# A change to a kernel

A Trainium2 kernel in raw Bass. Each change is traced through the code before it is run; then its result is given, and at the end why.

## The inputs

From the reference program:

~~~python
D_MODEL = 1024
BATCH = 1
SEQ = 512
DEPTH = 2
N_MIXERS = 2
N_SUBLAYERS = 3
ATTN_HEADS = 8
ATTN_HEAD_DIM = D_MODEL // (2 * ATTN_HEADS)
ATTN_V_DIM = 2 * ATTN_HEAD_DIM
Q_BLOCK = 128
NUM_BUCKETS = 32
MAX_DISTANCE = 128
HGRN_EXPAND = 128
HGRN_HEADS = D_MODEL // HGRN_EXPAND
HGRN_FORGET_DIM = HGRN_HEADS * HGRN_EXPAND
HGRN_HEAD_V = D_MODEL // HGRN_HEADS
HGRN_CHUNK = 64
D_FF = 2816
N_ATTN_LAYERS = (DEPTH + 1) // 2
N_HGRN_LAYERS = DEPTH // 2
EPS = 1e-6
DEPTH_2 = 1
GLA_HEADS = 4
GLA_DK = 48
GLA_DV = 96
GLA_GATE_RANK = 16
GLA_GATE_NORM = 16.0
GLA_CHUNK = 64
DSA_HEADS = 6
DSA_DH = 64
IDX_HEADS = 4
IDX_DIM = 32
TOPK_MAX = 256
QUERY_BLOCK = 128
POOL_GROUPS = 4
POOL_GC = 64
POOL_WINDOWS = (2, 4, 8, 16)
REL_BUCKETS = 32
REL_MAX_DIST = 128
GLA_W = GLA_HEADS * GLA_DV
DSA_W = DSA_HEADS * DSA_DH
POOL_W = POOL_GROUPS * POOL_GC
D_MIX = GLA_W + DSA_W + POOL_W
IN_COLS = sum(IN_SIZES)
_drawn_inputs = setup_inputs
def setup_inputs(seed=0):
    out = dict(first_inputs(seed))
    for name, value in second_inputs(seed + 1).items():
        if name != "x":
            out[name + "_2"] = value
    return out
def setup_inputs(seed=0):
    import zlib
    import numpy as np
    out = dict(_drawn_inputs(seed))
    spreads = {}
    factors = {'norm_g': 4.046,
     'attn_q_gain': 8.0,
     'attn_k_gain': 8.0,
     'attn_subln_gain': 8.0,
     'hgrn_out_gain': 25.08,
     'gla_gate_b_2': 18.137,
     'gla_norm_g_2': 22.685,
     'rel_bias_2': 64.0,
     'pool_scale_2': 18.654,
     'norm_g_2': 3.616,
     'gla_gate_w2_2': 3.954}
    for name, (base, spread) in spreads.items():
        noise = np.random.default_rng([zlib.crc32(name.encode()), seed]).standard_normal(out[name].shape)
        drawn = base * np.exp(spread * noise) if base else spread * noise
        out[name] = jnp.asarray(drawn.astype(out[name].dtype))
    for name, factor in factors.items():
        out[name] = (out[name] * factor).astype(out[name].dtype)
    return out
~~~

## The kernel

This version passes the check below. Parts that the changes do not touch are left out, as marked.

~~~python
from contextlib import ExitStack
import concourse.bass as bass
from concourse import mybir
P = 128
T = 512
D = 1024
KD = D // P
TT = T // P
FF = 2816
KF = FF // P
KH = KF // 2
SLOT = KH * P
EPS = 1e-6
HEADS = 8
HD = 64
LEVELS = 7
GH, GK, GV = 4, 48, 96
DH = 6
# ... lines 19 to 21 left out
NEG = -1.0e30
# ... lines 23 to 27 left out
AX_X = mybir.AxisListType.X
# ... lines 29 to 68 left out
        self.eng, self.own, self.count, self.last, self.i, self.per = eng, own, {}, None, None, {}
    def __call__(self, ins, sem=None):
        sem = sem or self.own
        ins.then_inc(sem, 1)
        self.count[sem.name] = self.count.get(sem.name, 0) + 1
        self.last = sem
# ... lines 75 to 79 left out
    def settle(self):
        if self.last is not None:
            self.eng.wait_ge(self.last, self.value(self.last))
# ... lines 83 to 96 left out
def program(nc, x, c, ada_w, ada_b, norm_g, ffn_w_in, ffn_w_down, attn_w_qkv, attn_w_o, attn_q_gain,
# ... lines 98 to 101 left out
    with ctx:
        def sb(name, shape, dt=F32, where=ctx):
            return where.enter_context(nc.sbuf_tensor(name, shape, dt))
        def sem(name):
            return ctx.enter_context(nc.semaphore(name))
        xT = sb("xT", [P, KD, T])
# ... lines 108 to 112 left out
        ada = sb("ada", [P, 4, D])
        ada_sum = sb("ada_sum", [P, D])
        ident = sb("ident", [P, P])
        ones = sb("ones", [P, P])
        halves = sb("halves", [P, P])
        rows = sb("rows", [P, 2, P])
        cols = sb("cols", [P, 2, P])
        mod = sb("mod", [P, 18 * KD])
        cact = sb("cact", [P, KD])
        scale_col = sb("scale_col", [P, KD])
        gate_col = sb("gate_col", [P, KD])
        small = sb("small", [P, 64])
        sumsq = sb("sumsq", [P, T])
        sq = sb("sq", [P, T])
        rstd = sb("rstd", [P, T])
        lnt = sb("lnt", [P, T])
        tmp = sb("tmp", [P, 4, T])
        eight = sb("eight", [P, 8])
        gend = sb("gend", [P, 2, 8])
        ph = ExitStack()
        g_hi = sb("g_hi", [P, KF, T], F32R, ph)
        g_lo = sb("g_lo", [P, KF, T], F32R, ph)
# ... lines 135 to 143 stand in the diff
        ak = sb("ak", [P, 2, T], F32, ph)
        av = sb("av", [P, 2, T], F32, ph)
        avT = sb("avT", [P, T], F32, ph)
# ... lines 147 to 155 left out
        ph = ExitStack()
# ... lines 157 to 160 left out
        hv = sb("hv", [P, TT, D], F32, ph)
# ... lines 162 to 171 left out
        ph = ExitStack()
# ... lines 173 to 177 left out
        toep2 = sb("toep2", [P, DH, T], F32, ph)
        z["gq"], z["gk"] = toep2[:, 0:2, :], toep2[:, 2:4, :]
        gst = toep2[:, 4:6, :].rearrange("p a n -> p (a n)")[:, 0:8 * GV].rearrange("p (c v) -> p c v", v=GV)
        chosen = sb("chosen", [P, TT, T], F32, ph)
        s2 = sb("s2", [P, 3, 1, T], F32, ph)
        spare = ada[:, :, :].rearrange("p a (b n) -> p (a b) n", n=T)
        work, at2 = spare[:, 0:6, :], spare[:, 6:8, :]
        o2 = ada_sum[:, :].rearrange("p (a n) -> p a n", n=T)
# ... lines 186 to 191 left out
        y8_hi = sb("y8_hi", [P, T], F32R, ph)
        y8_lo = sb("y8_lo", [P, T], F32R, ph)
        ph.close()
# ... lines 195 to 202 stand in the diff
        ada_used = sem("ada_used")
        ada_done = sem("ada_done")
# ... lines 205 to 210 stand in the diff
        x_ready = sem("x_ready")
        sq_ready = sem("sq_ready")
        sum_ready = sem("sum_ready")
        rms_ps = sem("rms_ps")
# ... lines 215 to 222 left out
        cact_ready = sem("cact_ready")
        act_own = sem("act_own")
        dve_own = sem("dve_own")
        pool_own = sem("pool_own")
        bias_ps = sem("bias_ps")
        bias_sb = sem("bias_sb")
        bias_out = sem("bias_out")
# ... lines 230 to 247 left out
        y_t = sem("y_t")
# ... lines 249 to 297 left out
        C_C, C_HG, C_LB, C_SUB, C_PS, C_QG, C_KG, C_GB, C_GN, C_AB = 64, 72, 80, 88, 89, 91, 92, 93, 95, 96
        L_EPS, L_ONE, L_NLAM, L_ZERO = 0, 1, 2, 3
        eps_c, one_c, nlam_c = small[:, 0:1], small[:, 1:2], small[:, 2:3]
        lb_c, lb1_c = small[:, 8:16], small[:, 16:24]
        subg_c = small[:, 3:4]
        qg_c = small[:, 4:5]
        bank_of = [0, 0]
        ada_v = ada_w.rearrange("l (k p) n -> l k p n", p=P)
# ... lines 306 to 312 left out
        block = ctx.enter_context(nc.Block())
        def plus(i, per, base):
            return base if i is None else i * per + base
# ... lines 316 to 322 stand in the diff
                if m >= FIRST["OUT"]:
                    total += 2
                elif m >= FIRST["P2"]:
                    total += len(SECOND[m - FIRST["P2"]][2])
                else:
                    total += 1
# ... lines 329 to 339 stand in the diff
                    load_ada(pool, q0, kk, q0 // 9, bass.ds(plus(i, D, (q0 % 9) * D), D), i)
        def hgrn_pool(pool, line):
# ... lines 342 to 370 left out
        def bias_tiles(act, dst, m, heads):
            src = bass.AP(tensor=bias_dram, offset=m * 8 * P * 640 + P - 1, ap=[[639, P], [P * 640, heads], [1, T]])
            act.dma_start(dst, src).then_inc(toep_in, 16)
        def split_hi(act, line, n, i=None):
# ... lines 375 to 378 left out
            act.wait_ge(landed[n % 4], plus(i, 16, base))
            if n >= 2:
                act.wait_ge(used, plus(i, 4, n - 1))
# ... lines 382 to 386 left out
        def split_lo(dve, line, n, i=None):
# ... lines 388 to 390 left out
            dve.wait_ge(hi_ready, plus(i, 4, n + 1))
# ... lines 392 to 399 left out
        def residual_dve(dve, line, n, j, i=None):
            jj = plus(i, 2, j)
            dve.wait_ge(used, plus(i, 4, n + 1))
# ... lines 403 to 407 left out
            dve.wait_ge(sq_ready, line.value(x_ready))
            line(nc.vector.tensor_tensor(sumsq[:, :], sumsq[:, :], sq[:, :], ALU.add), sum_ready)
        def residual_act(act, line, count, j, i=None):
            jj = plus(i, 2, j)
            act.wait_ge(x_ready, plus(i, 2, count))
            xj = xT[:, bass.ds(jj, 1), :].rearrange("p a n -> p (a n)") if i is not None else xT[:, j, :]
            line(nc.scalar.activation(sq[:, :], xj, ACT.Square), sq_ready)
        def product(pe, n, out_ap, xs, i=None, waits=None, rows_of=None):
            pe.wait_ge(lo_ready, plus(i, 4, n + 1))
# ... lines 417 to 455 left out
        def norm_pe(pe, m):
            pe.wait_ge(sum_ready, KD * (m + 1))
            nc.tensor.matmul(B[5][:, :], ones[:, :], sumsq[:, :], start=True, stop=True).then_inc(rms_ps, 1)
        def norm_act(act, line, m, after):
            nc.scalar.preload_act_table_set("natural_log_exp_and_others")
            act.wait_ge(rms_ps, m + 1)
            line(nc.scalar.activation(lnt[:, :], B[5][:, :], ACT.Ln, bias=eps_c, scale=1.0 / D))
            line.settle()
            line(nc.scalar.activation(rstd[:, :], lnt[:, :], ACT.Exp, scale=-0.5), rstd_ready)
            if after:
                nc.scalar.preload_act_table(after)
            if m == 7:
                return
            for j in range(KD):
                act.wait_ge(t_ready, KD * m + j + 1)
                shift = mod[:, 24 * m + j:24 * m + j + 1] if m < 6 else small[:, 7:8]
                line(nc.scalar.activation(h_hi[:, j, :], tmp[:, j % 4, :], ACT.Identity, bias=shift), hhi_ready)
# ... lines 473 to 480 stand in the diff
                line(nc.vector.tensor_copy(scale_col[:, :], cols[:, 0, 8 * m:8 * m + 8]))
                line(nc.vector.memset(gate_col[:, :], 1.0))
            dve.wait_ge(rms_ps, m + 1)
            line(nc.vector.memset(sumsq[:, :], 0.0))
# ... lines 485 to 488 left out
            def lower(j):
                dve.wait_ge(hhi_ready, KD * m + j + 1)
                shift = mod[:, 24 * m + j:24 * m + j + 1] if m < 6 else small[:, 7:8]
                line(nc.vector.scalar_tensor_tensor(out=h_lo[:, j, :], in0=tmp[:, j % 4, :], scalar=shift,
                                                    in1=h_hi[:, j, :].bitcast(F32), op0=ALU.add,
                                                    op1=ALU.subtract), h_ready)
            for j in range(KD):
                if j >= 4:
                    dve.wait_ge(h_ready, KD * m + j - 3)
                line(nc.vector.scalar_tensor_tensor(out=tmp[:, j % 4, :], in0=xT[:, j, :],
# ... lines 499 to 505 left out
        def ffn_pe(pe, name, fidx, q0, parts):
            n0 = FIRST[name]
            hb = KD * NORM_OF[name]
            def up(n, i, m, with_ada):
                for s in range(2):
                    pe.wait_ge(g_ready, plus(i, 2, 1 + KF * fidx + 2 * m + s))
                    for b in range(2):
                        product(pe, n + 2 * s + b, B[2 * s + b][:, :], H_TILES, i,
                                (h_ready, hb + 1) if s == b == 0 else None)
                if with_ada:
                    ada_pe(pe, q0 + m, i)
            if parts:
                with pe.Fori(0, parts) as i:
                    up(n0, i, 0, True)
            with pe.Fori(0, KF // 2 - parts) as i:
                up(n0 + 4 * parts, i, parts, False)
            pe.wait_ge(g_ready, 2 + KF * (fidx + 1))
            xb = KD * RES_OF[name]
            with pe.Fori(0, KD // 2) as i:
                for s in range(2):
                    pe.wait_ge(x_ready, plus(i, 2, xb + s - 1))
                    bank = B[s][:, :]
                    for b in range(2):
                        n = n0 + UP + 2 * s + b
                        pe.wait_ge(lo_ready, plus(i, 4, n + 1))
                        for k in range(KH):
                            f = b * KH + k
                            wh, wl = w_hi[:, n % 2, k * P:(k + 1) * P], w_lo[:, n % 2, k * P:(k + 1) * P]
                            nc.tensor.matmul(bank, wh, g_hi[:, f, :], start=(f == 0), stop=False)
                            nc.tensor.matmul(bank, wh, g_lo[:, f, :], start=False, stop=False)
# ... lines 536 to 565 stand in the diff
            m = min(b, P)
            if a < m:
                line(nc.vector.tensor_tensor(mod[:, a:m], B[4][:, a:m], cols[:, 1, a:m], ALU.add))
            if b > P:
                line(nc.vector.tensor_tensor(mod[:, P:b], B[4][:, P:b], cols[:, 0, C_AB:C_AB + b - P], ALU.add))
            line.settle()
        def ffn_act(act, line, name, fidx, parts):
            n0 = FIRST[name]
            def up(n, i, m):
                for s in range(2):
                    split_hi(act, line, n + 2 * s + 1, i)
                    split_hi(act, line, n + 2 * s + 2, i)
                    f0 = KF * fidx + 2 * m + s
                    act.wait_ge(used, plus(i, 4, n + 2 * s + 2))
                    if f0:
                        act.wait_ge(gt_ready, plus(i, 2, f0))
                    line(nc.scalar.activation(sq[:, :], B[2 * s][:, :], ACT.Silu), silu_ready)
                    act.wait_ge(gt_ready, plus(i, 2, f0 + 1))
                    fi = g_hi[:, bass.ds(plus(i, 2, 2 * m + s), 1), :].rearrange("p a n -> p (a n)")
                    line(nc.scalar.activation(fi, tmp[:, s, :], ACT.Copy), ghi_ready)
            if n0 == 0:
                up(n0, None, 0)
            k = 1 if n0 == 0 else 0
            line.loop(k, KF // 2 - 1, lambda i: up(n0 + 4 * k, i, k), ((hi_ready, 4), (silu_ready, 2), (ghi_ready, 2)))
            up(n0 + 4 * (KF // 2 - 1), None, KF // 2 - 1)
            xb = KD * RES_OF[name]
            def down(n, i, m):
                for s in range(2):
                    split_hi(act, line, n + 2 * s + 1, i)
                    split_hi(act, line, n + 2 * s + 2, i)
                    residual_act(act, line, xb + 2 * m + s + 1, 2 * m + s, i)
            line.loop(0, KD // 2 - 1, lambda i: down(n0 + UP, i, 0), ((hi_ready, 4), (sq_ready, 2)))
            down(n0 + UP + 4 * (KD // 2 - 1), None, KD // 2 - 1)
        def ffn_dve(dve, line, name, fidx, q0, parts):
            n0 = FIRST[name]
            def up(n, i, m, with_ada):
                for s in range(2):
                    split_lo(dve, line, n + 2 * s + 1, i)
                    if with_ada:
                        for kk in ((0, 1, 2), (5, 6, 7))[s]:
                            ada_dve(dve, line, q0 + m, kk, i)
                    split_lo(dve, line, n + 2 * s + 2, i)
                    f0 = KF * fidx + 2 * m + s
                    dve.wait_ge(silu_ready, plus(i, 2, f0 + 1))
                    dve.wait_ge(g_ready, plus(i, 2, f0 + 2))
                    line(nc.vector.tensor_tensor(tmp[:, s, :], sq[:, :], B[2 * s + 1][:, :], ALU.mult), gt_ready)
                    if with_ada:
                        for kk in ((3, 4), ())[s]:
                            ada_dve(dve, line, q0 + m, kk, i)
                    dve.wait_ge(ghi_ready, plus(i, 2, f0 + 1))
                    f = bass.ds(plus(i, 2, 2 * m + s), 1)
                    line(nc.vector.tensor_tensor(g_lo[:, f, :].rearrange("p a n -> p (a n)"), tmp[:, s, :],
                                                 g_hi[:, f, :].rearrange("p a n -> p (a n)").bitcast(F32),
                                                 ALU.subtract), g_ready)
# ... lines 620 to 628 stand in the diff
                    split_lo(dve, line, n + 2 * s + 2, i)
                    residual_dve(dve, line, n + 2 * s + 1, 2 * m + s, i)
            line.loop(0, KD // 2 - 1, lambda i: down(n0 + UP, i, 0), ((lo_ready, 4), (x_ready, 2), (sum_ready, 2)))
            down(n0 + UP + 4 * (KD // 2 - 1), None, KD // 2 - 1)
        def back_pe(pe, name, ybase, tiles, rows_of=None, pair=None):
            xb = KD * RES_OF[name]
            for j in range(KD):
                if j >= 2:
                    pe.wait_ge(x_ready, xb + j - 1)
                if j == 0:
                    pe.wait_ge(y_ready, ybase)
                xs = [tuple(half[0:(rows_of[k] if rows_of else P)] for half in (pair or y_pair)(k)) for k in range(tiles)]
# ... lines 641 to 781 left out
        def head_out_act(act, line, m, osb, osq, pv):
            act.wait_ge(pv_done, pv)
            if m:
                act.wait_ge(o_ss, m)
                act.wait_ge(y_t, m)
            line(nc.scalar.activation(osb, B[6][:, :], ACT.Copy))
            line(nc.scalar.activation(osq, B[6][:, :], ACT.Square), o_sq)
        def head_rs_act(act, line, m, bank, ors):
            act.wait_ge(o_ss, m + 1)
            if m:
                act.wait_ge(y_t, m)
# ... lines 793 to 795 left out
        def head_hi_act(act, line, m, hi, y):
            act.wait_ge(y_t, m + 1)
            line(nc.scalar.activation(hi, y, ACT.Copy), y_hi)
        def head_out_dve(dve, line, m, osb, gain, ors, y, gate=None, y1=None):
# ... lines 800 to 824 left out
        def attention_pe(pe):
            n0 = FIRST["QKV"]
            def sums(h):
# ... lines 828 to 830 left out
                nc.tensor.matmul(B[7][:, :], ones[:, :], osq1[:, :], start=True, stop=True).then_inc(o_ss, 1)
            def aux(b):
# ... lines 833 to 835 left out
                if b % 3 < 2:
                    nc.tensor.matmul(B[2][:, :], halves[:, :], sq[:, :], start=True, stop=True).then_inc(headss, 1)
# ... lines 838 to 905 left out
        def attention_dve(dve, line):
            n0 = FIRST["QKV"]
            def norm(b):
                if b % 3 == 2:
                    return
                dst = (aq, ak)[b % 3][:, (b // 3) % 2, :]
                gain = qg_c if b % 3 == 0 else cols[:, 0, C_KG:C_KG + 1]
# ... lines 913 to 1013 left out
        def hgrn_pe(pe):
# ... lines 1015 to 1046 left out
            for h in range(HEADS):
# ... lines 1048 to 1078 left out
                nc.tensor.matmul(B[7][:, :], ones[:, :], sq[:, :], start=True, stop=True).then_inc(o_ss, 1)
# ... lines 1080 to 1114 left out
        def hgrn_dve(dve, line):
            nlev = LEVELS + 1
            dve.wait_ge(toep_in, 32)
            def dist(h, v):
# ... lines 1119 to 1122 left out
                half = 1 << v
# ... lines 1124 to 1174 left out
        def second_pool(pool, line):
# ... lines 1176 to 1193 left out
            for h in range(GH):
# ... lines 1195 to 1197 left out
                line(g.affine_select(out=am, in_=am, compare_op=ALU.is_ge, fill=0.0, base=0,
                                     pattern=[[0, TT], [1, P]], channel_multiplier=-1))
# ... lines 1200 to 1209 left out
        def y_act(act, line, m, tile, r=P):
            act.wait_ge(y_t, m + 1)
            line(nc.scalar.activation(y_pair(tile)[0][0:r], tmp[0:r, 0, :], ACT.Copy), y_hi)
        def y_dve(dve, line, m, tile, r=P):
# ... lines 1214 to 1218 left out
        def second_pe(pe):
# ... lines 1220 to 1236 left out
            for t in range(2):
# ... lines 1238 to 1263 left out
                for r in range(2):
# ... lines 1265 to 1283 left out
                    t_.matmul(B[3][:, :], ones[0:GV, :], sq[0:GV, :], start=True, stop=True).then_inc(o_ss, 1)
# ... lines 1285 to 1305 left out
        def second_act(act, line):
            s_ = nc.scalar
            n0 = FIRST["P2"]
            for b, (kind, t, _) in enumerate(SECOND):
# ... lines 1310 to 1322 left out
                else:
                    dst = z[kind][:, :] if kind in ("qi", "ki", "gz") else z[kind][:, t, :]
# ... lines 1325 to 1331 left out
            for t in range(2):
# ... lines 1333 to 1351 left out
                for r in range(2):
# ... lines 1353 to 1356 left out
                    act.wait_ge(y_t, m)
# ... lines 1358 to 1374 left out
            def out_pair(h):
# ... lines 1376 to 1378 left out
                act.wait_ge(y_t, M2 + GH + 2 + h // 2)
# ... lines 1380 to 1386 left out
        def second_dve(dve, line):
            v_ = nc.vector
# ... lines 1389 to 1409 left out
            for t in range(2):
# ... lines 1411 to 1413 left out
                line(v_.tensor_tensor(work[:, t, :], z["gk"][:, t, :], gE[:, 2, :], ALU.mult))
                line.settle()
                line(v_.tensor_tensor(z["gk"][:, t, :], z["gk"][:, t, :], gE[:, 1, :], ALU.mult), gl_q)
# ... lines 1417 to 1419 left out
                line(v_.tensor_copy(gst[:, 1, :], B[5][:, 0:GV]))
                for ch in range(1, 7):
                    line.settle()
                    line(v_.scalar_tensor_tensor(out=gst[:, ch + 1, :], in0=gst[:, ch, :],
                                                 scalar=gE[:, 0, 64 * ch + 63:64 * ch + 64],
                                                 in1=B[5 + 2 * (ch % 2)][:, (ch // 2) * GV:(ch // 2 + 1) * GV],
                                                 op0=ALU.mult, op1=ALU.add), gl_s if ch == 6 else None)
                for r in range(2):
                    h = 2 * t + r
                    m = M2 + h
# ... lines 1430 to 1439 stand in the diff
                at, src, size = 0, u, 1
                sums = []
                line.settle()
                for _ in range(2 if t == 0 else 4):
                    dst = gE[:, at % 3, :] if at < 3 else o2[:, 1, :]
                    line(v_.tensor_copy(dst[:, 0:size], src[:, 0:size]))
                    line(v_.tensor_tensor(dst[:, size:T], src[:, size:T], src[:, 0:T - size], ALU.add))
                    line.settle()
                    src, size, at = dst, 2 * size, at + 1
                    sums.append((dst, size))
                for r in range(2):
                    s_w, w = sums[-2 + r]
                    p = slice(64 * r, 64 * r + 64)
                    line(v_.scalar_tensor_tensor(out=work[p, 4 + t, 16:T], in0=s_w[p, 16:T], scalar=1.0 / w,
                                                 in1=u[p, 16:T], op0=ALU.mult, op1=ALU.subtract))
                    line(v_.tensor_tensor(work[p, 4 + t, 0:16], s_w[p, 0:16], poolc[p, t, :], ALU.mult))
# ... lines 1456 to 1467 left out
            for i in range(1, TT):
# ... lines 1469 to 1480 left out
                src = score
                for r in range(TOPK // 8):
                    line.settle()
                    line(v_.max(eight[:, :], src))
                    if r < TOPK // 8 - 1:
                        line.settle()
                        line(v_.match_replace(work[:, 5, 0:w], eight[:, :], src, -3.3e38))
                        src = work[:, 5, 0:w]
# ... lines 1489 to 1505 left out
            def gate_pair(h):
# ... lines 1507 to 1511 left out
                line(v_.tensor_tensor(tmp[:, 0, :], o2[:, (h // 2) % 2, :], z["dgate"][:, h // 2, :], ALU.mult), y_t)
# ... lines 1513 to 1515 left out
            step = rows_dve(dve, line, U2, DH, 1, ((6, gate_pair), (8, lo_pair)))
            for u in range(DH * TT + DRAIN):
                step(u)
        @block.sync
        def _(sp):
            sp.dma_start(x_rows[:, :, :], x[0].rearrange("(t p) d -> p t d", p=P)).then_inc(setup2, 16)
            def slot(n, k):
                return raw[:, n % 4, 0:k * P].rearrange("p (k n) -> p k n", n=P)
            def load(n, src, i=None, k=KD):
# ... lines 1525 to 1533 stand in the diff
                    for b in range(4):
                        col = bass.ds(plus(i, 2 * P, m * 2 * P + (b // 2) * P + (b % 2) * FF), P)
                        load(n + b, up_v[l, s, :, :, col], i)
# ... lines 1537 to 1540 left out
                if parts > k:
                    with sp.Fori(0, parts - k) as i:
                        up(n0 + 4 * k, i, k, True)
                    k = parts
                with sp.Fori(0, KF // 2 - k) as i:
                    up(n0 + 4 * k, i, k, False)
                with sp.Fori(0, KD // 2) as i:
                    for b in range(4):
                        load(n0 + UP + b, down_v[l, s, b % 2, :, :, bass.ds(plus(i, 2 * P, (b // 2) * P), P)], i, KH)
# ... lines 1550 to 1554 left out
            with sp.Fori(0, 2) as i:
                for b in range(12):
                    sp.wait_ge(lo_ready, plus(i, 12, FIRST["QKV"] + b - 3))
# ... lines 1558 to 1562 left out
            for b, (kind, j) in enumerate(HORDER):
                col = HCOL[kind] * D + j * P
# ... lines 1565 to 1568 left out
            for b, (kind, t, pieces) in enumerate(SECOND):
                n = FIRST["P2"] + b
                sp.wait_ge(lo_ready, n - 3)
                for m, (col, width, at) in enumerate(pieces):
                    sp.dma_start(slot(n, KD)[:, :, at:at + width],
                                 in2_v[0][:, :, col:col + width]).then_inc(landed[n % 4], 16)
            for j in range(KD):
                n = FIRST["OUT"] + j
                sp.wait_ge(lo_ready, n - 3)
                sp.dma_start(slot(n, 9)[0:GV, 0:GH, :],
                             w_out_2[0, 0:GH * GV, j * P:(j + 1) * P].rearrange("(k p) n -> p k n", p=GV))\
                    .then_inc(landed[n % 4], 16)
                sp.dma_start(slot(n, 9)[:, GH:9, :],
                             w_out_2[0, GH * GV:, j * P:(j + 1) * P].rearrange("(k p) n -> p k n", p=P))\
                    .then_inc(landed[n % 4], 16)
            for t in range(TT):
                sp.wait_ge(fin_sb, 2 * (t + 1))
                sp.dma_start(out[0, t * P:(t + 1) * P, :], tmp_out(t)).then_inc(out_done[t % 2], 16)
            for i in range(2):
                sp.wait_ge(out_done[i], 16 * TT // 2)
        @block.gpsimd
# ... lines 1590 to 1648 stand in the diff
            pool.wait_ge(used, FIRST["P2"])
            second_pool(pool, line)
        @block.scalar
# ... lines 1652 to 1675 stand in the diff
            back_act(act, line, "WO")
            norm_act(act, line, 2, ACT.Silu)
            ffn_act(act, line, "F1", 1, 9)
            norm_act(act, line, 3, ACT.Silu)
            ffn_act(act, line, "F2", 2, 0)
# ... lines 1681 to 1685 left out
            norm_act(act, line, 5, ACT.Silu)
            ffn_act(act, line, "F3", 3, 0)
# ... lines 1688 to 1691 left out
            for t in range(TT):
# ... lines 1693 to 1695 left out
                for hf in range(2):
                    line(s.activation(tmp[:, 2 * (t % 2) + hf, :], B[2 * (t % 2) + hf][:, :], ACT.Copy), fin_sb)
        @block.vector
# ... lines 1699 to 1723 stand in the diff
            line.settle()
            line(v.tensor_scalar(nlam_c, small[:, 56:57], LAMBDA_INIT, None, ALU.subtract))
            line(v.tensor_tensor(small[:, 48:56], small[:, 48:56], small[:, 16:24], ALU.mult))
            line.settle()
# ... lines 1728 to 1747 stand in the diff
            norm_dve(dve, line, 2)
            ffn_dve(dve, line, "F1", 1, 9, 9)
            norm_dve(dve, line, 3)
            ffn_dve(dve, line, "F2", 2, 0, 0)
# ... lines 1752 to 1756 left out
            ffn_dve(dve, line, "F3", 3, 0, 0)
# ... lines 1758 to 1761 left out
            for j in range(KD):
                line(v.scalar_tensor_tensor(out=xT[:, j, :], in0=xT[:, j, :], scalar=scale_col[:, j:j + 1],
                                            in1=rstd[:, :], op0=ALU.mult, op1=ALU.mult), fin_t)
# ... lines 1765 to 1790 stand in the diff
            norm_pe(pe, 2)
            ffn_pe(pe, "F1", 1, 9, 9)
            norm_pe(pe, 3)
            ffn_pe(pe, "F2", 2, 0, 0)
# ... lines 1795 to 1799 left out
            ffn_pe(pe, "F3", 3, 0, 0)
            norm_pe(pe, 6)
            second_pe(pe)
            back_pe(pe, "OUT", 2 * HEADS + 9, 9, [GV] * GH + [P] * 5)
# ... lines 1804 to 1821 left out
def halving_masks():
# ... lines 1823 to 1825 left out
    for v in range(7):
        half = 1 << v
# ... lines 1828 to 1858 left out
~~~

## The check

Each version is built for the chip and then run in the instruction-level simulator with its race detector on. The run must end, and the outputs must be finite and agree with the reference within bounds. A version can fail by a data race, a semaphore race, a deadlock, NaN or inf, wrong values, a read of memory that it has not written, or a refusal by the build. The simulator fills memory that was never written with NaN and refuses most reads of bytes that still belong to an earlier tile.

## Change 1, to the kernel above

~~~diff
--- before.py
+++ after.py
@@ -135,9 +135,10 @@
         ph.close()
         ph = ExitStack()
         x_rows = sb("x_rows", [P, TT, D], F32, ph)
-        bias_row = sb("bias_row", [8, 2, 640], F32, ph)
         lamb = sb("lamb", [P, 4, HD], F32, ph)
-        table = sb("table", [33, 640 + 16], F32, ph)
+        table = sb("table", [33, 768], F32, ph)
+        ada_first = sb("ada_first", [P, 16, D], F32, ph)
+        bias_row = sb("bias_row", [14, 640], F32, ph)
         ph.close()
         ph = ExitStack()
         aq = sb("aq", [P, 2, T], F32, ph)
@@ -195,8 +196,8 @@
         B = [ctx.enter_context(nc.psum_tensor(f"bank{i}", [P, T], F32)) for i in range(8)]
         bias_dram = nc.dram_tensor("bias_scratch", (2, 8, P, 640), F32)
         landed = [sem(f"landed{i}") for i in range(4)]
+        first_landed = [sem(f"first_landed{i}") for i in range(16)]
         ada_landed = [sem(f"ada_landed{i}") for i in range(4)]
-        ada_landed_sw = [sem(f"ada_landed_sw{i}") for i in range(4)]
         hi_ready = sem("hi_ready")
         lo_ready = sem("lo_ready")
         used = sem("used")
@@ -205,6 +206,11 @@
         setup = sem("setup")
         setup2 = sem("setup2")
         const_ready = sem("const_ready")
+        ident_ready = sem("ident_ready")
+        tables_in = sem("tables_in")
+        setup_sw = sem("setup_sw")
+        row_ps = sem("row_ps")
+        row_sb = sem("row_sb")
         turned = sem("turned")
         cols_ready = sem("cols_ready")
         x_turned = sem("x_turned")
@@ -316,7 +322,7 @@
         HORDER = [("q", j) for j in range(8)] + [("v", j) for j in range(8)] + \
                  [("g", j) for j in range(8)] + [("f", j) for j in range(8)]
         HCOL = {"q": 0, "f": 1, "v": 2, "g": 3}
-        FFN = (("F0", 0, 0, 3, 6), ("F1", 0, 1, 9, 9), ("F2", 1, 0, 0, 0), ("F3", 1, 1, 0, 0))
+        FFN = (("F0", 0, 0, 2, 7), ("F1", 0, 1, 9, 9), ("F2", 1, 0, 0, 0), ("F3", 1, 1, 0, 0))
         def landings(n):
             total = 0
             for m in range(n % 4, n + 1, 4):
@@ -329,11 +335,11 @@
             return 16 * total
         def tmp_out(t):
             return tmp[:, 2 * (t % 2):2 * (t % 2) + 2, :]
+        def first_tile(q, kk):
+            return ada_first[:, 8 * q + kk, :]
         def load_ada(pool, q, kk, l, col, i=None):
-            if q or kk >= 4:
-                pool.wait_ge(ada_used, plus(i, 8, 8 * q + kk - 3))
-            pool.dma_start(ada[:, kk % 4, :], ada_v[l, kk, :, col])\
-                .then_inc((ada_landed if q < 3 else ada_landed_sw)[kk % 4], 16)
+            pool.wait_ge(ada_used, plus(i, 8, 8 * (q - 1) + kk - 3 if 8 * (q - 2) + kk >= 4 else 8))
+            pool.dma_start(ada[:, kk % 4, :], ada_v[l, kk, :, col]).then_inc(ada_landed[kk % 4], 16)
         def ada_loads(pool, q0, parts):
             with pool.Fori(0, parts) as i:
                 for kk in range(8):
@@ -473,8 +479,9 @@
         def norm_dve(dve, line, m):
             if m < 6:
                 line(nc.vector.tensor_scalar(scale_col[:, :], mod[:, 24 * m + 8:24 * m + 16], 1.0, None, ALU.add))
-                line(nc.vector.tensor_scalar(gate_col[:, :], mod[:, 24 * m + 16:24 * m + 24],
-                                             1.0 if m % 3 == 1 else 0.5, None, ALU.mult))
+                if m:
+                    line(nc.vector.tensor_scalar(gate_col[:, :], mod[:, 24 * m + 16:24 * m + 24],
+                                                 1.0 if m % 3 == 1 else 0.5, None, ALU.mult))
                 line.settle()
                 line(nc.vector.tensor_tensor(scale_col[:, :], scale_col[:, :], cols[:, 0, 8 * m:8 * m + 8], ALU.mult))
             else:
@@ -536,30 +543,45 @@
                             last = nc.tensor.matmul(bank, wl, g_hi[:, f, :], start=False, stop=(f == KF - 1))
                         last.then_inc(used, 1)
         def ada_pe(pe, q, i=None):
-            pe.wait_ge(ada_used, plus(i, 8, 8 * q + 8))
+            pe.wait_ge(ada_used, plus(i, 8, 8 * q))
             for j in range(KD):
                 col = B[4][:, bass.ds(plus(i, 8, 8 * q + j), 1)] if i is not None else B[4][:, 8 * q + j:8 * q + j + 1]
-                last = nc.tensor.matmul(col, ada_total(q)[:, j * P:(j + 1) * P], ones[:, 0:1], start=True, stop=True)
+                last = nc.tensor.matmul(col, ada_sum[:, j * P:(j + 1) * P], ones[:, 0:1], start=True, stop=True)
             last.then_inc(ada_done, 1)
-        def ada_total(q):
-            return tmp[:, 0:2, :].rearrange("p a n -> p (a n)") if q == 1 else ada_sum[:, :]
+        def ada_first_pe(pe, kk):
+            pe.wait_ge(first_landed[kk], 16)
+            for half in range(2):
+                last = nc.tensor.matmul(B[6 + half][0:1, :], cact[:, kk:kk + 1],
+                                        first_tile(0, kk)[:, half * T:(half + 1) * T],
+                                        start=(kk == 0), stop=(kk == KD - 1))
+            if kk == KD - 1:
+                last.then_inc(row_ps, 1)
+        def ada_row_act(act, line):
+            act.wait_ge(row_ps, 1)
+            for half in range(2):
+                line(nc.scalar.activation(sq[0:1, :] if half else lnt[0:1, :], B[6 + half][0:1, :], ACT.Copy), row_sb)
+        def ada_row_pe(pe):
+            for j in range(KD):
+                if j % 4 == 0:
+                    pe.wait_ge(row_sb, j // 4 + 1)
+                row = (sq if j // 4 else lnt)[0:1, (j % 4) * P:(j % 4 + 1) * P]
+                last = nc.tensor.matmul(B[4][:, j:j + 1], row, ones[0:1, 0:1], start=True, stop=True)
+            last.then_inc(ada_done, 1)
         def ada_dve(dve, line, q, kk, i=None):
-            total = ada_total(q)
-            if q < 3:
-                dve.wait_ge(ada_landed[kk % 4], 16 * (2 * q + kk // 4 + 1))
+            if q == 1:
+                dve.wait_ge(first_landed[8 + kk], 16)
+                tile = first_tile(1, kk)
             else:
-                dve.wait_ge(ada_landed_sw[kk % 4], plus(i, 32, 16 * (2 * (q - 3) + kk // 4 + 1)))
+                dve.wait_ge(ada_landed[kk % 4], plus(i, 32, 16 * (2 * (q - 2) + kk // 4 + 1)))
+                tile = ada[:, kk % 4, :]
             if kk == 0:
-                if q == 2:
-                    dve.wait_ge(ada_done, 1)
-                elif q > 2:
+                if q > 1:
                     dve.wait_ge(ada_done, plus(i, 1, q))
-                line(nc.vector.tensor_scalar(total, ada[:, 0, :], cact[:, 0:1], None, ALU.mult), ada_used)
+                line(nc.vector.tensor_scalar(ada_sum[:, :], tile, cact[:, 0:1], None, ALU.mult), ada_used)
             else:
-                dve.wait_ge(ada_used, plus(i, 8, 8 * q + kk))
-                line(nc.vector.scalar_tensor_tensor(out=total, in0=ada[:, kk % 4, :],
-                                                    scalar=cact[:, kk:kk + 1], in1=total,
-                                                    op0=ALU.mult, op1=ALU.add), ada_used)
+                dve.wait_ge(ada_used, plus(i, 8, 8 * (q - 1) + kk))
+                line(nc.vector.scalar_tensor_tensor(out=ada_sum[:, :], in0=tile, scalar=cact[:, kk:kk + 1],
+                                                    in1=ada_sum[:, :], op0=ALU.mult, op1=ALU.add), ada_used)
         def ada_take(dve, line, q0, parts):
             dve.wait_ge(ada_done, q0 + parts)
             a, b = 8 * q0, 8 * (q0 + parts)
@@ -620,9 +642,13 @@
             per = ((lo_ready, 4), (gt_ready, 2), (g_ready, 2))
             line.loop(0, parts, lambda i: up(n0, i, 0, True), per + ((ada_used, 8),))
             line.loop(parts, KF // 2 - 1, lambda i: up(n0 + 4 * parts, i, parts, False), per)
+            if n0 == 0:
+                dve.wait_ge(bias_out, 16 * 14)
             up(n0 + 4 * (KF // 2 - 1), None, KF // 2 - 1, False)
             if parts:
                 ada_take(dve, line, q0, parts)
+            if n0 == 0:
+                line(nc.vector.tensor_scalar(gate_col[:, :], mod[:, 16:24], 0.5, None, ALU.mult))
             def down(n, i, m):
                 for s in range(2):
                     split_lo(dve, line, n + 2 * s + 1, i)
@@ -1430,10 +1456,10 @@
                     dve.wait_ge(o_rs, m + 1)
                     dve.wait_ge(y_ready, m)
                     gain = cols[0:GV, 0, C_GN:C_GN + 1]
-                    line(v_.scalar_tensor_tensor(out=sumsq[0:GV, :], in0=o2[0:GV, 0, :], scalar=gain,
+                    line(v_.scalar_tensor_tensor(out=lnt[0:GV, :], in0=o2[0:GV, 0, :], scalar=gain,
                                                  in1=rstd[0:GV, :], op0=ALU.mult, op1=ALU.mult))
                     line.settle()
-                    line(v_.tensor_tensor(tmp[0:GV, 0, :], sumsq[0:GV, :], z["ggate"][0:GV, h, :], ALU.mult), y_t)
+                    line(v_.tensor_tensor(tmp[0:GV, 0, :], lnt[0:GV, :], z["ggate"][0:GV, h, :], ALU.mult), y_t)
                     y_dve(dve, line, m, h, GV)
             for t in range(2):
                 u = z["pu"][:, t, :]
@@ -1525,9 +1551,10 @@
                 if n >= 4 or i is not None:
                     sp.wait_ge(lo_ready, plus(i, 4, n - 3))
                 sp.dma_start(slot(n, k), src).then_inc(landed[n % 4], 16)
-            for q in range(3):
-                for kk in range(8):
-                    load_ada(sp, q, kk, 0, slice(q * D, (q + 1) * D))
+            for kk in range(KD):
+                for q in range(2):
+                    sp.dma_start(first_tile(q, kk), ada_v[0, kk, :, q * D:(q + 1) * D])\
+                        .then_inc(first_landed[8 * q + kk], 16)
             def feed_forward(name, l, s, q0, parts):
                 n0 = FIRST[name]
                 def up(n, i, m, with_ada):
@@ -1590,59 +1617,39 @@
         def _(pool):
             line = Line(pool, pool_own)
             g = nc.gpsimd
-            line.settle()
-            line(g.memset(rows[:, :, :], 0.0))
-            line.settle()
-            line(g.memset(table[:, :], NEG))
-            line.settle()
             line(g.memset(ident[:, :], 0.0))
             line.settle()
-            line(g.memset(ones[:, :], 1.0))
-            line.settle()
-            line(g.memset(halves[:, :], 0.0))
-            line.settle()
-            line(g.memset(sumsq[:, :], 0.0))
-            line.settle()
-            line(g.memset(small[:, :], 0.0))
-            line.settle()
             line(g.affine_select(out=ident[:, :], in_=ident[:, :], compare_op=ALU.not_equal, fill=1.0, base=0,
-                                 pattern=[[-1, P]], channel_multiplier=1))
-            line.settle()
-            line(g.memset(halves[0:HD, 0:HD], 1.0))
-            line.settle()
-            line(g.memset(halves[HD:P, HD:P], 1.0))
-            line.settle()
-            line(g.memset(small[:, 0:1], EPS))
-            line.settle()
-            line(g.memset(small[:, 1:2], 1.0))
-            line.settle()
-            line(g.memset(small[:, 7:8], 0.0), const_ready)
-            line.settle()
+                                 pattern=[[-1, P]], channel_multiplier=1), ident_ready)
             r = rows[:, 0, :]
-            def small_load(dst, src):
-                pool.dma_start(dst, src).then_inc(setup, 16)
-            small_load(r[0:48, :], norm_g.rearrange("l s (k p) -> (l s k) p", p=P))
-            small_load(r[48:56, :], norm_g_2.rearrange("l (k p) -> (l k) p", p=P))
-            small_load(r[56:64, :], final_norm_g_2.rearrange("(k p) -> k p", p=P))
+            def small_load(dst, src, landed_in=setup_sw):
+                pool.dma_start(dst, src).then_inc(landed_in, 16)
+            pool.wait_ge(const_ready, 1)
             small_load(r[64:72, :], c.rearrange("b (k p) -> (b k) p", p=P))
-            small_load(r[72:80, :], hgrn_out_gain.rearrange("b (k p) -> (b k) p", p=P))
-            small_load(r[80:88, :], hgrn_lb_logits.rearrange("b (k p) -> (b k) p", p=P))
             small_load(r[88:89, :], attn_subln_gain)
             small_load(r[89:91, :], pool_scale_2.rearrange("b (k p) -> (b k) p", p=P))
             for m in range(2):
-                small_load(r[91:92, HD * m:HD * m + HD], attn_q_gain)
-                small_load(r[92:93, HD * m:HD * m + HD], attn_k_gain)
                 for t in range(2):
                     small_load(r[93 + t:94 + t, 64 * m:64 * m + GK],
                                gla_gate_b_2[:, 2 * GK * t + GK * m:2 * GK * t + GK * m + GK])
             small_load(r[95:96, 0:GV], gla_norm_g_2)
-            ada_b_rows = ada_b.rearrange("l (k p) -> (l k) p", p=P)
-            small_load(r[96:112, :], ada_b_rows[128:144, :])
-            small_load(rows[:, 1, :], ada_b_rows[0:128, :])
-            small_load(table[:, 0:640], bucket_rows)
-            small_load(table[0:32, 640:648], rel_bias)
-            small_load(table[0:32, 648:654], rel_bias_2)
-            small_load(lamb[:, :, :], attn_lambda[0].rearrange("(a r) d -> a r d", a=1).broadcast_to((P, 4, HD)))
+            small_load(r[91:92, 0:HD], attn_q_gain)
+            small_load(r[92:93, 0:HD], attn_k_gain)
+            small_load(table[:, 0:640], bucket_rows, tables_in)
+            small_load(table[0:32, 640:648], rel_bias, tables_in)
+            small_load(table[0:32, 648:654], rel_bias_2, tables_in)
+            small_load(lamb[:, :, :], attn_lambda[0].rearrange("(a r) d -> a r d", a=1).broadcast_to((P, 4, HD)),
+                       tables_in)
+            pool.wait_ge(bias_sb, 2)
+            for kk in range(4):
+                load_ada(pool, 2, kk, 0, slice(2 * D, 3 * D))
+            for h in range(14):
+                pool.dma_start(bias_dram.ap()[h // 8, h % 8:h % 8 + 1, :, :],
+                               bias_row[h:h + 1, :].rearrange("h (a n) -> h a n", a=1).broadcast_to((1, P, 640)))\
+                    .then_inc(bias_out, 16)
+                if h == 6:
+                    for kk in range(4, 8):
+                        load_ada(pool, 2, kk, 0, slice(2 * D, 3 * D))
             ada_loads(pool, 3, 6)
             ada_loads(pool, 9, 9)
             hgrn_pool(pool, line)
@@ -1652,24 +1659,40 @@
         def _(act):
             line = Line(act, act_own)
             s = nc.scalar
+            r = rows[:, 0, :]
+            def small_load(dst, src):
+                act.dma_start(dst, src).then_inc(setup, 16)
             act.wait_ge(const_ready, 1)
+            small_load(r[0:48, :], norm_g.rearrange("l s (k p) -> (l s k) p", p=P))
+            small_load(r[48:56, :], norm_g_2.rearrange("l (k p) -> (l k) p", p=P))
+            small_load(r[56:64, :], final_norm_g_2.rearrange("(k p) -> k p", p=P))
+            small_load(r[72:80, :], hgrn_out_gain.rearrange("b (k p) -> (b k) p", p=P))
+            small_load(r[80:88, :], hgrn_lb_logits.rearrange("b (k p) -> (b k) p", p=P))
+            ada_b_rows = ada_b.rearrange("l (k p) -> (l k) p", p=P)
+            small_load(r[96:112, :], ada_b_rows[128:144, :])
+            small_load(rows[:, 1, :], ada_b_rows[0:128, :])
+            small_load(r[91:92, HD:2 * HD], attn_q_gain)
+            small_load(r[92:93, HD:2 * HD], attn_k_gain)
+            nc.scalar.preload_act_table(ACT.Silu)
+            def square(j):
+                act.wait_ge(x_ready, j + 1)
+                if j:
+                    act.wait_ge(sum_ready, j)
+                line(s.activation(sq[:, :], xT[:, j, :], ACT.Square), sq_ready)
+            for j in range(4):
+                square(j)
             act.wait_ge(cols_ready, 1)
             line(s.activation(cact[:, :], cols[:, 0, C_C:C_C + 8], ACT.Silu), cact_ready)
+            for j in range(4, KD):
+                square(j)
             act.wait_ge(cols_ready, 2)
             nc.scalar.preload_act_table_set("natural_log_exp_and_others")
             line(s.activation(small[:, 44:46], small[:, 42:44], ACT.Exp), cact_ready)
             line(s.activation(small[:, 48:56], small[:, 8:16], ACT.Exp), cact_ready)
-            act.wait_ge(bias_sb, 4)
-            for m, heads in ((0, HEADS), (1, DH)):
-                act.dma_start(bias_dram.ap()[m, 0:heads, :, :],
-                              bias_row[0:heads, m:m + 1, :].broadcast_to((heads, P, 640))).then_inc(bias_out, 16)
-            for j in range(KD):
-                act.wait_ge(x_ready, j + 1)
-                line(s.activation(sq[:, :], xT[:, j, :], ACT.Square), sq_ready)
+            ada_row_act(act, line)
             split_hi(act, line, 0)
             norm_act(act, line, 0, ACT.Silu)
-            act.wait_ge(bias_out, 32)
-            ffn_act(act, line, "F0", 0, 6)
+            ffn_act(act, line, "F0", 0, 7)
             norm_act(act, line, 1, None)
             bias_tiles(act, toep1[:, :, :], 0, HEADS)
             attention_act(act, line)
@@ -1699,25 +1722,56 @@
         def _(dve):
             line = Line(dve, dve_own)
             v = nc.vector
+            line(v.memset(rows[:, :, :], 0.0))
+            line(v.memset(table[:, :], NEG))
+            line.settle()
+            line(v.memset(small[:, :], 0.0), const_ready)
+            line(v.memset(ones[:, :], 1.0))
+            line(v.memset(halves[:, :], 0.0))
+            line(v.memset(sumsq[:, :], 0.0))
+            line.settle()
+            line(v.memset(halves[0:HD, 0:HD], 1.0))
+            line(v.memset(halves[HD:P, HD:P], 1.0))
+            line(v.memset(small[:, 0:1], EPS))
+            line(v.memset(small[:, 1:2], 1.0))
+            line(v.memset(small[:, 7:8], 0.0), const_ready)
+            line.settle()
+            def take_x(j):
+                dve.wait_ge(x_turned, j + 1)
+                line(v.tensor_copy(xT[:, j, :], B[j % 4][:, :]), x_ready)
+            def add_square(j):
+                dve.wait_ge(sq_ready, j + 1)
+                line(v.tensor_tensor(sumsq[:, :], sumsq[:, :], sq[:, :], ALU.add), sum_ready)
+                line.settle()
+            for j in range(4):
+                take_x(j)
+                if j:
+                    add_square(j - 1)
             dve.wait_ge(turned, 1)
             line(v.tensor_copy(cols[:, :, :], B[7][:, 0:2 * P].rearrange("p (a n) -> p a n", n=P)), cols_ready)
-            line.settle()
-            for m in range(2):
-                line(v.tensor_tensor(lnt[:, m * HD:(m + 1) * HD], lamb[:, 2 * m, :], lamb[:, 2 * m + 1, :], ALU.mult))
-            line.settle()
-            line(v.tensor_reduce(small[:, 42:44], lnt[:, 0:2 * HD].rearrange("p (a n) -> p a n", n=HD), AX_X, ALU.add))
+            for j in range(4, KD):
+                take_x(j)
+                add_square(j - 1)
             line(v.tensor_tensor(lb_c, cols[:, 0, C_LB:C_LB + 8], cols[:, 0, C_LB:C_LB + 8], ALU.subtract))
             line(v.tensor_scalar(qg_c, cols[:, 0, C_QG:C_QG + 1], HD ** -0.5, None, ALU.mult))
             line(v.tensor_scalar(subg_c, cols[:, 0, C_SUB:C_SUB + 1], 1.0 - LAMBDA_INIT, None, ALU.mult))
             for col in (41, 46):
                 line(v.memset(small[:, col:col + 1], 0.0), g_ready)
+            dve.wait_ge(tables_in, 16 * 4)
+            for m in range(2):
+                line(v.tensor_tensor(lnt[:, m * HD:(m + 1) * HD], lamb[:, 2 * m, :], lamb[:, 2 * m + 1, :], ALU.mult))
+            line.settle()
+            line(v.tensor_reduce(small[:, 42:44], lnt[:, 0:2 * HD].rearrange("p (a n) -> p a n", n=HD), AX_X, ALU.add))
             line.settle()
             line(v.memset(small[:, 47:48], 0.0), cols_ready)
-            for m, heads in ((0, HEADS), (1, DH)):
-                dve.wait_ge(bias_ps, 2 * m + 1)
-                line(v.tensor_copy(bias_row[0:heads, m, 0:T], B[0 + m][0:heads, :]), bias_sb)
-                dve.wait_ge(bias_ps, 2 * m + 2)
-                line(v.tensor_copy(bias_row[0:heads, m, T:640], B[2 + m][0:heads, 0:P]), bias_sb)
+            add_square(KD - 1)
+            dve.wait_ge(bias_ps, 1)
+            line(v.tensor_copy(bias_row[:, 0:T], B[4][0:14, :]), bias_sb)
+            dve.wait_ge(bias_ps, 2)
+            line(v.tensor_copy(bias_row[:, T:640], B[5][0:14, 0:P]), bias_sb)
+            dve.wait_ge(cact_ready, 1)
+            for kk in range(3):
+                ada_dve(dve, line, 1, kk)
             dve.wait_ge(cact_ready, 3)
             line(v.tensor_tensor(small[:, 56:57], small[:, 45:46], small[:, 44:45], ALU.subtract))
             line(v.reciprocal(small[:, 16:24], small[:, 48:56]))
@@ -1728,20 +1782,12 @@
             line(v.tensor_tensor(lb_c, small[:, 48:56], small[:, 48:56], ALU.subtract))
             line.settle()
             line(v.tensor_scalar(lb1_c, lb_c, -1.0, 1.0, ALU.mult, ALU.add))
-            for j in range(KD):
-                dve.wait_ge(x_turned, j + 1)
-                line(v.tensor_copy(xT[:, j, :], B[j % 4][:, :]), x_ready)
-                ada_dve(dve, line, 0, j)
-                dve.wait_ge(sq_ready, j + 1)
-                line(v.tensor_tensor(sumsq[:, :], sumsq[:, :], sq[:, :], ALU.add), sum_ready)
-            for q in (1, 2):
-                for kk in range(8):
-                    ada_dve(dve, line, q, kk)
+            for kk in range(3, KD):
+                ada_dve(dve, line, 1, kk)
             split_lo(dve, line, 0)
-            ada_take(dve, line, 0, 3)
+            ada_take(dve, line, 0, 2)
             norm_dve(dve, line, 0)
-            dve.wait_ge(bias_out, 32)
-            ffn_dve(dve, line, "F0", 0, 3, 6)
+            ffn_dve(dve, line, "F0", 0, 2, 7)
             norm_dve(dve, line, 1)
             attention_dve(dve, line)
             back_dve(dve, line, "WO")
@@ -1765,26 +1811,35 @@
         @block.tensor
         def _(pe):
             t = nc.tensor
-            pe.wait_ge(const_ready, 1)
-            pe.wait_ge(setup, 16 * 23)
-            t.transpose(B[7][:, 0:P], rows[:, 0, :], ident[:, :])
-            t.transpose(B[7][:, P:2 * P], rows[:, 1, :], ident[:, :]).then_inc(turned, 1)
-            for m, heads in ((0, HEADS), (1, DH)):
-                rb = table[:, 640 + 8 * m:640 + 8 * m + heads]
-                t.matmul(B[0 + m][0:heads, :], rb, table[:, 0:T], start=True, stop=True).then_inc(bias_ps, 1)
-                t.matmul(B[2 + m][0:heads, 0:P], rb, table[:, T:640], start=True, stop=True).then_inc(bias_ps, 1)
-            pe.wait_ge(bias_sb, 4)
+            pe.wait_ge(ident_ready, 1)
             pe.wait_ge(setup2, 16)
-            for j in range(KD):
+            def turn_x(j):
                 if j >= 4:
                     pe.wait_ge(x_ready, j - 3)
                 for tt in range(TT):
                     last = t.transpose(B[j % 4][:, tt * P:(tt + 1) * P], x_rows[:, tt, j * P:(j + 1) * P], ident[:, :])
                 last.then_inc(x_turned, 1)
-            for q in range(3):
-                ada_pe(pe, q)
+            for j in range(4):
+                turn_x(j)
+            pe.wait_ge(setup, 16 * 9)
+            pe.wait_ge(setup_sw, 16 * 10)
+            t.transpose(B[7][:, 0:P], rows[:, 0, :], ident[:, :])
+            t.transpose(B[7][:, P:2 * P], rows[:, 1, :], ident[:, :]).then_inc(turned, 1)
+            for j in range(4, KD):
+                turn_x(j)
+            pe.wait_ge(cact_ready, 1)
+            pe.wait_ge(const_ready, 2)
+            pe.wait_ge(tables_in, 16 * 4)
+            t.matmul(B[4][0:14, :], table[:, 640:654], table[:, 0:T], start=True, stop=True).then_inc(bias_ps, 1)
+            t.matmul(B[5][0:14, 0:P], table[:, 640:654], table[:, T:640], start=True, stop=True).then_inc(bias_ps, 1)
+            pe.wait_ge(cols_ready, 1)
+            pe.wait_ge(bias_sb, 2)
             norm_pe(pe, 0)
-            ffn_pe(pe, "F0", 0, 3, 6)
+            for kk in range(KD):
+                ada_first_pe(pe, kk)
+            ada_row_pe(pe)
+            ada_pe(pe, 1)
+            ffn_pe(pe, "F0", 0, 2, 7)
             norm_pe(pe, 1)
             attention_pe(pe)
             back_pe(pe, "WO", HEADS, KD, None, lambda k: (y1_hi[:, k, :], y1_lo[:, k, :]))
~~~

### Trace

1. The hunks in the diff's order.
 - Phase tiles: `table` widened, `ada_first` [P,16,D] new, `bias_row` becomes [14,640].
 - Semaphores: `first_landed` ×16, `ident_ready`, `tables_in`, `setup_sw`, `row_ps`, `row_sb` added; `ada_landed_sw` gone.
 - FFN table: F0 takes q0=2, parts=7.
 - `load_ada`: new wait thresholds, one landed set.
 - `norm_dve`: no `gate_col` for m=0.
 - Ada routines: `ada_first_pe`, `ada_row_act`, `ada_row_pe` new, on B[4], B[6], B[7], `lnt`, `sq`; `ada_pe` and `ada_dve` recounted.
 - `ffn_dve`: `bias_out` wait and late `gate_col`.
 - `second_dve`: scratch moves from `sumsq` to `lnt`.
 - sync: 16 first tiles loaded.
 - gpsimd: memsets mostly gone, fewer loads, bias writes to DRAM.
 - scalar: nine small loads, squares, the row copy, `bias_out` wait gone.
 - vector: memsets, x copies and bias copies reordered.
 - tensor: new order, `norm_pe(pe, 0)` ahead of the ada row.

2. Does the new phase fit under `g_hi`/`g_lo`? `g_hi` and `g_lo` take 22·2048 = 45056 bytes each, 90112 together. The setup phase takes 16384 + 1024 + 3072 + 65536 + 2560 = 88576. It stays within the largest of these two phases, so this overlay needs no growth.

3. Can F0 overwrite setup tiles still in use? `ada_first` lies at 20480–86016 and `bias_row` at 86016–88576. `bias_row` is inside `g_lo` from byte 40960, which is f = 20 and 21. These are written by DVE in the last `up`, after `dve.wait_ge(bias_out, 16 * 14)`. The q=0 tiles overlap `g_hi` f = 10–21, written by ACT after `used` from matmuls issued behind `ada_first_pe` on PE; and `g_lo` f = 0–3, written after that chain too. The q=1 tiles overlap `g_lo` f = 4–19, read and written by DVE itself, and between the two `ada_take` waits `ada_done` 2, which PE raises behind `ada_used` 8. The overlay is guarded.

4. Do the setup counts agree? ACT issues norm_g, norm_g_2, final, out_gain, lb, two ada_b, q and k halves: 9, matching `16 * 9`. Pool issues c, subln, pool_scale, four gate_b, norm_g, q, k: 10, matching `16 * 10`. `tables_in` gets bucket, two rel_bias and lamb: 4. Row and table memsets settle before the first `const_ready`, which both issuers wait for. Row 91 is split 0:64 and 64:128, so the two queues do not overlap.

5. Does the x/square pipeline stall? DVE runs take_x(0), take_x(1), add_square(0), …; ACT `square(1)` needs `sum_ready` 1, given by add_square(0). `square(3)` needs 3, given after take_x(3). DVE then waits `turned`, fed by the small loads, which ACT issued before its squares. Middle: `square(4)` needs x_ready 5 and sum_ready 4, both produced after the cols copy. Last: `square(7)` needs sum_ready 7; ACT then waits `cols_ready` 2, which DVE gives before add_square(7). There is no cycle.

6. Bias path: `table[:, 640:654]` is [33,14], so B[4][0:14] and B[5][0:14, 0:128] are legal outputs. DVE copies them, `bias_sb` reaches 2, and both PE and Pool wait for it. Fourteen DMAs give 224, a full-count wait, which the Trainium skill's DMA page requires for landed data. ACT's later `bias_tiles` read is ordered through DVE's wait and the F0 results that follow it, so the removed ACT wait is covered.

7. Ada counts: q=1 brings `ada_used` to 8, q=2 to 16, and `ada_pe` waits 8·q. `ada_done` is 1 after the row and 2 after q=1; q=2 kk=0 waits 2. Loads: kk=4 at q=2 waits 9, the release of slot 0; q=3 kk=0 waits 13, again the release of slot 0. The last loop trip follows by steps of 8 and 32. F0 consumes kk as 0,1,2,3,4,5,6,7. Pool's second half, blocked inside the bias loop, is released by the first F0 trip, before DVE reaches its `bias_out` wait. The counts hold.

8. The late `gate_col`: it follows `ada_take`, which settles, and q=2 fills mod 16:24. The residual waits `used` of a matmul behind a later `lo_ready` from DVE, so the value has landed.

9. Banks for the row: B[7] was read for `cols`, and PE waits `cols_ready` 1; B[4] and B[5] are freed by `bias_sb` 2. `sq` was last read by add_square(7), and `norm_pe` waits `sum_ready` 8 before the row matmuls, so `row_ps` orders ACT's write into `sq[0:1]`. DVE's use of `lnt` is closed by `cols_ready` 2.

10. Is `lnt` free again when `norm_act(act, line, 0, ...)` writes it? PE order is `norm_pe(pe, 0)`, which increments `rms_ps` to 1, then eight `ada_first_pe`, then `ada_row_pe`. The latter waits `row_sb` and reads `(sq if j // 4 else lnt)[0:1, ...]`: j = 0–3 read `lnt`.
 ACT order is `ada_row_act`, `split_hi(act, line, 0)`, then `act.wait_ge(rms_ps, m + 1)` and `activation(lnt[:, :], B[5][:, :], ACT.Ln, ...)`. With m=0 the wait asks for 1, which PE supplied before it started the row. ACT had already observed `row_ps`, which also comes after `rms_ps`.
 So the wait adds nothing about the four `lnt` reads. `row_sb` orders ACT's copies before PE's reads, but only in that direction.

11. Can something else close it? `split_hi` for n=0 prints a wait on `landed[0]`, set by sync, and its `used` wait applies only for `n >= 2`. A few of its lines are left out. The printed consumers of `ada_done` are on DVE, in `ada_dve` and `ada_take`; between the row copies and Ln, ACT shows no wait on anything DVE produces after `ada_take`. The table preload carries no wait on PE. The Trainium skill's overview says that the engines run in parallel and synchronize only through semaphores. Thus Ln's write of partition 0 of `lnt` and PE's reads of `lnt[0:1]` are unordered. An early Ln would also corrupt the shift column.

12. `second_dve`: `lnt` is written after `o_rs` m+1, and `y_t` is raised after the read; ACT's printed `y_t` wait guards the next head. The deciding ACT lines are partly left out, so nothing is charged there.

13. Weighing: counts, overlay and the startup handshakes close. The open place is the write-after-read on `lnt` between ACT's first normalisation and PE's row turn, opened by `norm_pe` standing before the row work. It is present on every schedule as a missing order, and comes early in the run. The race detector should report it before any value is compared.

Verdict before the run: it fails with a data race (chance of passing: 10 in 100).

### Result

The version failed with a data race.

~~~text
RaceCondition: Single-core race (core 0)
WRITE(lnt) without proper synchronization with prior op WRITE(lnt) which is Activation instruction #21, but this WRITE is only synchronized with Activation instructions through #18.
Prior Instruction I-1439 : ACT Activation wait:S[row_ps]>=1 out=[dt.float32@lnt_set:[[512, 1], [1, 512]]] in=[dt.float32@bank6_set:[[512, 1], [1, 512]], 0, 1, 0] func=ActivationFunctionType.Copy  update:S[row_sb]++1
Current Instruction I-1445 : ACT Activation wait:S[rms_ps]>=1 out=[dt.float32@lnt_set:[[512, 128], [1, 512]]] in=[dt.float32@bank5_set:[[512, 128], [1, 512]], dt.float32@small_set:[[64, 128], [1, 1]], 0.0009765625, 0] func=ActivationFunctionType.Ln  update:S[act_own]++1
~~~

## Trying a fix

Steps 10 and 11 found this missing order. The message names its write-after-write side: Ln `I-1445`, waiting only `rms_ps`, against the row copy `I-1439`, instruction #21, with ACT synchronized through #18. Waiting `ada_done` 1 covers both the copies and PE's reads.

~~~diff
--- before.py
+++ after.py
@@ -1692,4 +1692,5 @@
             ada_row_act(act, line)
             split_hi(act, line, 0)
+            act.wait_ge(ada_done, 1)
             norm_act(act, line, 0, ACT.Silu)
             ffn_act(act, line, "F0", 0, 7)
~~~

PE raises `ada_done` to 1 only after `row_sb` 1 and 2 and the eight row matmuls, so Ln follows the copies and the reads of `lnt`. Later increments come from PE in order. PE needs nothing from ACT's normalisation to get there, so no cycle appears. The remaining risk is a second fault behind the early stop, in the late overlays or the `lnt` scratch of `second_dve`, where ACT lines are left out. Chance of passing: 80 in 100.

The patched version passed the check.

The pass confirms that `act.wait_ge(ada_done, 1)` closes the order on `lnt` without a deadlock, and that no second fault shows in the simulator; the patched version was not run on a chip. It is a cure: the row stays in `lnt` and `sq`, and all other parts of the change stay. It gives up the overlap of Ln with the row matmuls. No run tested the `lnt` scratch of `second_dve` alone.

## Why change 1 failed

The deciding rule is the message's: a later write by ACT must be synchronized with an earlier write of the same bytes, even when both are ACT's, so an increment raised before the earlier write proves nothing about it. Before the change `lnt` held no row: DVE's lambda products were its only printed earlier use, closed by ACT's wait for `cols_ready` 2.

Chip: the Trainium skill's page "PSUM — Partial Sum Buffer" gives ScalarE a strict FIFO queue, so ACT's two writes start in order; harm from that pair was not shown. PE's row reads against Ln are a cross-engine hazard that the queue does not order, and one wait covers both.

The trace in hindsight. Step 10 decided it: the `rms_ps` wait of 1 is met before the row work, and `row_sb` holds only PE. It reached the right tile, the right Ln and the missing wait, but charged PE's four `lnt` reads, while the message names ACT's own copy, a write-after-write that the trace does not state. The PE pair stays unreported, though the printed code supports it; the wait on `ada_done` orders both. Recounted: 88576 of 90112 bytes, 9, 10 and 4 loads, 224, and thresholds 9 and 13 all hold. Step 11 partly rested on left-out `split_hi` lines; the message confirms that nothing there ordered the copy. The patched version keeps every other line of the change and still writes the row into `sq` and `lnt`; its pass holds for the simulator only.

To carry over. When a change stages new data in a scratch tile such as `lnt`, find the tile's next writer and check that the waits before it order it after both the staging write, even one on the same engine, and that write's readers on other engines. A semaphore raised before the staging, here `rms_ps`, proves nothing about it.
